# A change to a kernel

A Trainium2 kernel in raw Bass. Each change is traced through the code before it is run; then its result is given, and at the end why.

## The inputs

From the reference program:

~~~python
D_MODEL = 1024
BATCH = 1
SEQ = 256
DEPTH = 1
HEAD_DIM = 64
SWA_HEADS = 4
SWA_KV_HEADS = 2
SWA_WINDOW = 128
SWA_BLOCK = 128
MOBA_HEADS = 4
MOBA_BLOCK = 256
MOBA_TOPK = 3
MOBA_QCHUNK = 64
DN_HEADS = 4
DN_HEAD_DIM = 128
DN_CONV = 4
DN_CHUNK = 64
D_FF = 2816
FFN_CONV = 3
NORM_EPS = 1e-6
NEG_INF = -1e30
SWA_Q = SWA_HEADS * HEAD_DIM
SWA_KV = SWA_KV_HEADS * HEAD_DIM
MOBA_W = MOBA_HEADS * HEAD_DIM
DN_W = DN_HEADS * DN_HEAD_DIM
MIX_WIDTH = SWA_Q + MOBA_W + DN_W
IN_SPLIT_SIZES = (SWA_Q, SWA_KV, SWA_KV, MOBA_W, MOBA_W, MOBA_W, 3 * DN_W, DN_W, DN_HEADS, DN_HEADS)
IN_WIDTH = SWA_Q + 2 * SWA_KV + 3 * MOBA_W + 4 * DN_W + 2 * DN_HEADS
DEPTH_2 = 2
CHUNK = 64
N_A = DEPTH_2 // 2
N_B = DEPTH_2 - N_A
GMLP_BLOCK = 128
GATE_DIM = 2 * D_MODEL
A_GROUPS = 8
A_GROUP_DIM = GATE_DIM // A_GROUPS
B_HEADS = 8
QK_NOPE = 128
QK_ROPE = 64
V_HEAD = 128
Q_LORA = 384
KV_LORA = 256
ROPE_THETA = 10000.0
Q_BLOCK = 128
D_FF_2 = 4 * D_MODEL
EPS = 1e-6
def setup_inputs(seed=0):
    out = dict(first_inputs(seed))
    for name, value in second_inputs(seed + 1).items():
        if name != "x":
            out[name + "_2"] = value
    return out
def setup_inputs(seed=0):
    import zlib
    import numpy as np
    out = dict(_drawn_inputs(seed))
    spreads = {}
    factors = {'ffn_conv_b': 3.253,
     'a_ln_v_g_2': 7.473,
     'a_ln_v_b_2': 8.0,
     'b_q_norm_g_2': 8.0,
     'kv_src_norm_g_2': 7.498,
     'kv_a_norm_g_2': 6.149}
    for name, (base, spread) in spreads.items():
        noise = np.random.default_rng([zlib.crc32(name.encode()), seed]).standard_normal(out[name].shape)
        drawn = base * np.exp(spread * noise) if base else spread * noise
        out[name] = __import__('jax').numpy.asarray(drawn.astype(out[name].dtype))
    for name, factor in factors.items():
        out[name] = (out[name] * factor).astype(out[name].dtype)
    return out
~~~

## The kernel

This version passes the check below. Parts that the changes do not touch are left out, as marked.

~~~python
import math
from contextlib import ExitStack
import concourse.bass as bass
from concourse import mybir
ALU = mybir.AluOpType
ACT = mybir.ActivationFunctionType
F32 = mybir.dt.float32
F32R = mybir.dt.float32r
I32 = mybir.dt.int32
AX_X = mybir.AxisListType.X
P = 128
S = 256
TB = S // P
# ... lines 14 to 21 left out
PERIOD = 6
EPS = 1e-6
ROOM = 17300
HD = 64
NH = 4
# ... lines 27 to 33 stand in the diff
FT1 = FF1 // P
GATE = 2048
TWO_PI = 2.0 * math.pi
C1 = 6.28125
C2 = 0.0019350051879882812
# ... lines 39 to 44 left out
T_ID, T_TRI, T_BLK, T_NEG, T_LEV = 0, 128, 256, 384, 512
T_MLA = T_LEV + LEVELS * P
# ... lines 47 to 49 left out
def build(nc, I, out, stages):
    ctx = ExitStack()
    with ctx:
# ... lines 53 to 68 left out
        ident = sb("ident", [P, P])
# ... lines 70 to 74 left out
        banks = ctx.enter_context(nc.psum_tensor("ps", [P, 8, 512], F32))
        ps = [banks[:, b, :] for b in range(8)]
# ... lines 77 to 188 left out
        def split_lo(dve, u, i=0):
# ... lines 190 to 198 left out
            else:
                nc.vector.tensor_tensor(w_lo[:, s, 0:n], raw[:, r, 0:n], w_hi[:, s, 0:n].bitcast(F32),
                                        ALU.subtract).then_inc(lo_ready, 1)
# ... lines 202 to 208 left out
        def half_split_lo(dve, u, h):
            dve.wait_ge(hi_ready if h else half_hi, u + 1)
            nc.vector.tensor_tensor(k_half(w_lo[:, u, :], h), k_half(raw[:, u, :], h), k_half(w_hi[:, u, :], h).bitcast(F32),
                                    ALU.subtract).then_inc(lo_ready if h else half_lo, 1)
        def half_of_split_lo(dve, u, h):
            s, r = u % SPL, u % RAW
            dve.wait_ge(hi_ready, u + 1)
            nc.vector.tensor_tensor(k_half(w_lo[:, s, :], h), k_half(raw[:, r, :], h), k_half(w_hi[:, s, :], h).bitcast(F32),
                                    ALU.subtract).then_inc(lo_ready if h else half_lo, 1)
# ... lines 218 to 233 left out
        def features(o, w, c, act, k, wait=None):
# ... lines 235 to 239 left out
        def tokens(o, w, c, act, k, tb, wait=None):
# ... lines 241 to 260 left out
        def start_act_dmas(act):
            act.dma_start(ident[:], I["table"][:, T_ID:T_ID + P]).then_inc(id_in, 16)
# ... lines 263 to 280 left out
        def start_pe(pe):
# ... lines 282 to 285 left out
            pe.transpose(W[3][:, 197:285], pstage[0:88, 2, :], ident[0:88, 0:88]).then_inc(par_tr, 1)
        def gain_pe(pe):
            pe.wait_ge(id_in, 16)
            pe.wait_ge(g_in, 16)
            pe.transpose(W[3][:, 0:KT], pstage[0:KT, 0, :], ident[0:KT, 0:KT]).then_inc(par_tr, 1)
        def gain_act(act):
            act.wait_ge(par_tr, 1)
            nc.scalar.copy(par[:, 0:KT], W[3][:, 0:KT]).then_inc(par_ok, 1)
        def start_act(act):
            act.wait_ge(par_tr, 2)
            nc.scalar.copy(par[:, KT:NPAR], W[3][:, KT:NPAR]).then_inc(par_ok, 1)
# ... lines 297 to 384 left out
        def norm_hi(act, n, gain):
# ... lines 386 to 389 left out
            for t in range(KT):
# ... lines 391 to 394 left out
                if gain is None:
                    nc.scalar.copy(hT_hi[:, t, :], turned(n, t)).then_inc(n_hi, 1)
                else:
                    nc.scalar.mul(hT_hi[:, t, :], turned(n, t), par[:, gain + t:gain + t + 1]).then_inc(n_hi, 1)
        def norm_lo(dve, n, gain, tiles=range(KT)):
            for t in tiles:
                dve.wait_ge(n_hi, n_hi_count[n] + t + 1)
                if gain is None:
                    nc.vector.tensor_tensor(hT_lo[:, t, :], turned(n, t), hT_hi[:, t, :].bitcast(F32),
                                            ALU.subtract).then_inc(n_lo, 1)
                else:
                    nc.vector.scalar_tensor_tensor(hT_lo[:, t, :], turned(n, t), par[:, gain + t:gain + t + 1],
                                                   hT_hi[:, t, :].bitcast(F32), ALU.mult, ALU.subtract).then_inc(n_lo, 1)
# ... lines 408 to 456 left out
        def block_turn(pe, n, h, tb):
            pe.wait_ge(x_done, 4 * (n - 1) + 2 * tb + h + 1)
            for i in range(8 * h + 4 * tb, 8 * h + 4 * tb + 4):
# ... lines 460 to 462 left out
                pe.transpose(block_at(i), X[:, tb, t * P:(t + 1) * P], ident[:]).then_inc(n_tr, 1)
# ... lines 464 to 468 left out
        def block_lo(dve, n, gain, i0, i1):
            for i in range(i0, i1):
                t, tb = BLOCKS[i]
                dve.wait_ge(n_hi, n_hi_count[n] + i + 1)
                nc.vector.scalar_tensor_tensor(hT_lo[:, t, tb * P:(tb + 1) * P], block_at(i), par[:, gain + t:gain + t + 1],
                                               hT_hi[:, t, tb * P:(tb + 1) * P].bitcast(F32), ALU.mult, ALU.subtract).then_inc(n_lo, 1)
# ... lines 475 to 563 left out
        def up(o, u, wait=None):
            w = weights(u, KT)
            for t in range(PAIR):
                mm = features(o[:, t * S:(t + 1) * S], w, slice(t * P, (t + 1) * P), HT, KT, wait if t == 0 else None)
# ... lines 568 to 686 left out
        def plain_act(act, f, per, func, n, extra=None):
            def step(j, m, u, i):
# ... lines 689 to 691 left out
                last = isinstance(j, int) and j == f.pairs - 1
# ... lines 693 to 695 left out
                nc.scalar.copy(act_hi[:, m, :], act_f[:, m, :]).then_inc(f.hi, 1)
# ... lines 697 to 706 left out
        def plain_dve(dve, f, per, factor, n, extra=None):
            def step(j, m, u, i):
# ... lines 709 to 712 left out
                nc.vector.tensor_tensor(tiles2(act_tmp, m), W[m][:].rearrange("p (t s) -> p t s", t=PAIR),
                                        rrow.unsqueeze(1).to_broadcast([P, PAIR, S]), ALU.mult).then_inc(f.r, 1)
# ... lines 715 to 719 left out
                last = isinstance(j, int) and j == f.pairs - 1
# ... lines 721 to 723 left out
                nc.vector.tensor_tensor(act_lo[:, m, :], act_f[:, m, :], act_hi[:, m, :].bitcast(F32),
                                        ALU.subtract).then_inc(f.lo, 1)
# ... lines 726 to 761 left out
        def mlp_act(act, f, n, extra=None):
            def step(j, m, u, i):
                first = isinstance(j, int) and j == 0
                last = isinstance(j, int) and j == f.pairs - 1
# ... lines 766 to 769 left out
                else:
                    act.wait_ge(f.f, f.base + j)
                    nc.scalar.copy(tiles2(act_tmp, m % 3), banks[:, b:b + 2, S:2 * S]).then_inc(f.t, 1)
# ... lines 773 to 775 left out
                nc.scalar.copy(act_hi[:, m % 3, :], act_f[:, m % 3, :]).then_inc(f.hi, 1)
# ... lines 777 to 785 left out
        def mlp_dve(dve, f, n, extra=None):
            def step(j, m, u, i):
                first = isinstance(j, int) and j == 0
                last = isinstance(j, int) and j == f.pairs - 1
# ... lines 790 to 802 left out
                nc.vector.tensor_tensor(act_lo[:, m % 3, :], act_f[:, m % 3, :], act_hi[:, m % 3, :].bitcast(F32),
                                        ALU.subtract).then_inc(f.lo, 1)
# ... lines 805 to 826 left out
        def ffn_pe(pe, f, n):
            def first_step(u):
# ... lines 829 to 835 left out
                features(W[2][:, S:2 * S], w, slice(P, 2 * P), HT, KT).then_inc(unit_used, 1)
            def step(j, m, u, i):
                one = isinstance(j, int) and j == 1
                last = isinstance(j, int) and j == f.pairs - 1
# ... lines 840 to 856 left out
        def ffn_act(act, f):
# ... lines 858 to 876 left out
            def ending(j, m, u):
# ... lines 878 to 891 left out
                for t in range(PAIR):
                    c = slice(t * S, (t + 1) * S)
                    act.wait_ge(f.f, j + 1 + t)
                    nc.scalar.copy(act_hi[:, m, c], g[:, c]).then_inc(f.hi, 1)
            act.wait_ge(par_ok, 2)
            act.wait_ge(row_ps, 1)
            nc.scalar.copy(rrow, ACC[3][:, 0:S]).then_inc(row_sb, 1)
            step(0, 0, f.u0, 0)
            each_pair(act, f, 2, step, lambda j: f.u0 + 3 * j - 1, ending)
        def ffn_dve(dve, f):
            def step(j, m, u, i):
                first = isinstance(j, int) and j == 0
                for half in range(2):
                    bank, y = scaled[:, 2 * m + half, :], act_tmp[:, 2 * m + half, :]
                    z = tiles2(scaled, 2 * m + half)
                    if first:
                        dve.wait_ge(unit_used, u + half + 1 + i * PERIOD)
                        nc.vector.tensor_tensor(z, W[2 * half][:].rearrange("p (t s) -> p t s", t=PAIR),
                                                rrow.unsqueeze(1).to_broadcast([P, PAIR, S]), ALU.mult).then_inc(f.r, 1)
                    else:
# ... lines 912 to 914 left out
                        nc.vector.tensor_tensor(z, z, rrow.unsqueeze(1).to_broadcast([P, PAIR, S]), ALU.mult).then_inc(f.r, 1)
# ... lines 916 to 933 left out
                nc.vector.tensor_tensor(act_lo[:, m, :], act_f[:, m, :], act_hi[:, m, :].bitcast(F32),
                                        ALU.subtract).then_inc(f.lo, 1)
                if not first:
                    split_lo(dve, u + 5, i)
            def ending(j, m, u):
                y, z, g = act_tmp[:, 2 * m:2 * m + 2, :], scaled[:, 2 * m:2 * m + 2, :], act_f[:, m, :]
                def products(half, tiles):
                    dve.wait_ge(unit_used, u + half + 1)
                    for t in tiles:
                        c = slice(t.start * S, t.stop * S)
                        n = t.stop - t.start
                        nc.vector.tensor_tensor(z[:, half, c].rearrange("p (t s) -> p t s", t=n),
                                                W[2 * half][:, c].rearrange("p (t s) -> p t s", t=n),
                                                rrow.unsqueeze(1).to_broadcast([P, n, S]), ALU.mult).then_inc(f.r, 1)
# ... lines 948 to 968 left out
                for t in range(PAIR):
                    c = slice(t * S, (t + 1) * S)
                    dve.wait_ge(f.hi, j + 1 + t)
                    nc.vector.tensor_tensor(act_lo[:, m, c], g[:, c], act_hi[:, m, c].bitcast(F32), ALU.subtract).then_inc(f.lo, 1)
# ... lines 973 to 1042 left out
        def gmlp_ws_pe(pe, n):
# ... lines 1044 to 1046 left out
            pe.transpose(ACC[2][:, 0:2 * GT], lnr[0:2 * GT, :], ident[0:2 * GT, 0:2 * GT]).then_inc(s_wt, 1)
        def gmlp_ws_dve(dve, n):
# ... lines 1049 to 1055 left out
            nc.vector.memset(wsT[CH:P, :, 0:CH], 0.0).then_inc(s_wz, 1)
# ... lines 1057 to 1127 left out
        def gmlp_act(act, n, f):
            u0 = first_unit["gmlp"]
            act.wait_ge(n_rstd, TB * n + TB)
            for q in range(4):
                split_hi(act, u0 + 2 * q + 3)
                if q == 3:
                    act.wait_ge(row_ps, 2)
                    nc.scalar.copy(rrow, ACC[0][:, 0:S]).then_inc(row_sb, 1)
# ... lines 1136 to 1224 left out
        def at_turn(pe, gr):
# ... lines 1226 to 1228 left out
            for kb in range(gr.tb + 1):
                for h in range(NH):
                    tr = pe.transpose(turn_bank(gr, kb)[:, h * P:(h + 1) * P], pr[:, h, kb * P:(kb + 1) * P], ident[:])
                tr.then_inc(a_t, 1)
# ... lines 1233 to 1241 left out
        def at_max(dve, gr):
# ... lines 1243 to 1245 left out
            for b in range(gr.tb + 1):
                h0, h1 = heads_of(gr, b)
                dve.wait_ge(a_s, gr.nb0 + b + 1)
                bank = score_bank(gr, b)[:].rearrange("p (h k) -> p h k", k=gr.n)
# ... lines 1250 to 1269 left out
        def at_norm(dve, gr):
# ... lines 1271 to 1279 left out
            nc.vector.tensor_tensor(pr, pr, m[:, 20:24].unsqueeze(2).to_broadcast([P, NH, gr.n]), ALU.mult).then_inc(a_p, 1)
        def at_copy(act, gr):
            if gr.g >= 1:
                act.wait_ge(a_o, gr.g)
            for kb in range(gr.tb + 1):
                act.wait_ge(a_t, gr.nb0 + kb + 1)
                nc.scalar.copy(PT[:, kb, :, :], turn_bank(gr, kb)[:].rearrange("p (h q) -> p h q", h=NH)).then_inc(a_pt, 1)
        def at_hi(act, gr):
            act.wait_ge(a_o, gr.g + 1)
            dst, src = gr.where["out"](hT_hi, out_bank(gr))
            nc.scalar.copy(dst, src).then_inc(a_oh, 1)
        def at_lo(dve, gr):
# ... lines 1292 to 1294 left out
            nc.vector.tensor_tensor(lo, src, hi.bitcast(F32), ALU.subtract).then_inc(a_ol, 1)
        def at_keep(act, gr, x):
            act.wait_ge(a_o, gr.g + 1)
            dst, src = gr.where["out"](x, out_bank(gr))
            nc.scalar.copy(dst, src).then_inc(a_ol, 1)
# ... lines 1300 to 1325 left out
        Q_BANKS = ((W[2], W[3]), (ACC[0], ACC[1]), (ACC[2], W[0]), (ACC[3], W[2]))
# ... lines 1327 to 1380 left out
        def queries_pe(g, u):
# ... lines 1382 to 1385 left out
            features(b1[:, 0:S], w, slice(256, 384), cqT, 3).then_inc(unit_used, 1)
# ... lines 1387 to 1394 left out
        def mla_pe(pe, n, gs):
# ... lines 1396 to 1410 left out
            features(W[2][:, S:2 * S], w, slice(P, 2 * P), HT, KT).then_inc(unit_used, 1)
# ... lines 1412 to 1469 left out
        def mla_act(act, n, gs):
# ... lines 1471 to 1482 left out
            nc.scalar.copy(rkv, W[3][:, 0:S]).then_inc(row_sb, 1)
# ... lines 1484 to 1491 left out
            def queries(g):
                act.wait_ge(unit_used, u0 + (5, 6, 8, 9)[g])
                nc.scalar.copy(qnT[:, 2 * g:2 * g + 2, :], Q_BANKS[g][0][:].rearrange("p (h s) -> p h s", h=2)).then_inc(m_qn, 1)
# ... lines 1495 to 1562 left out
        def mla_dve(dve, n, gs):
            u0 = first_unit["mla"]
            def rope(g):
                bank = Q_BANKS[g][1]
# ... lines 1567 to 1570 left out
                for c in range(0, P, ROPE // 2):
                    src, to = slice(c, c + ROPE // 2), slice(c ^ ROPE // 2, (c ^ ROPE // 2) + ROPE // 2)
                    nc.vector.tensor_tensor(b[to], bank[src, 0:S], sinT[src], ALU.mult).then_inc(m_rp, 1)
                nc.vector.tensor_tensor(a, bank[:, 0:S], cosT, ALU.mult).then_inc(m_rp, 1)
                dve.wait_ge(m_rp, 5 * g + 5)
                nc.vector.tensor_tensor(qpe[:, g, :], a, b, ALU.subtract).then_inc(m_rq, 1)
            def keys(g):
                dve.wait_ge(unit_used, u0 + (4, 7)[g])
                for b in range(2):
                    h = 4 * g + 2 * b
                    nc.vector.tensor_tensor(knT[:, h:h + 2, :], KEY_BANKS[g][b][:].rearrange("p (h s) -> p h s", h=2),
                                            rkv.unsqueeze(1).to_broadcast([P, 2, S]), ALU.mult).then_inc(m_kev, 1)
            def latent_lo(dst, bank, t, gain, done):
                dve.wait_ge(m_chi, done)
                nc.vector.scalar_tensor_tensor(dst[1][:, t, :], bank, par[:, gain + t:gain + t + 1],
                                               dst[0][:, t, :].bitcast(F32), ALU.mult, ALU.subtract).then_inc(m_clo, 1)
# ... lines 1587 to 1649 left out
        Lm, Em, Dm, Ym = (cut(G8, P) for _ in range(4))
        msk = cut(3 + LEVELS, P)
# ... lines 1652 to 1655 left out
        un, wTm, orow, At = Dm, Lm, Lm, Ym
        EM = rows[:].rearrange("p (g e) -> p g e", g=G8)
# ... lines 1658 to 1672 left out
        gcl = small(2, G8)
        eg, egd, egl, bg = (small(G8) for _ in range(4))
        ss, sse, ri = small(G8), small(G8), small(G8)
        oss, ose, ori, qeps = small(G8), small(G8), small(G8), small(G8)
# ... lines 1677 to 1681 left out
        v_o, v_y, v_m, v_e, v_u, v_d, v_dc = (sem(f"v_{x}") for x in ("o", "y", "m", "e", "u", "d", "dc"))
# ... lines 1683 to 1685 left out
        f_sq, f_ss, f_se, f_ri, f_o, f_tr, f_hi, f_lo, f_zd = (sem(f"f_{x}") for x in ("sq", "ss", "se", "ri", "o", "tr", "hi", "lo", "zd"))
        def four(bank):
            return bank[:].rearrange("p (h e) -> p h e", h=NH)
        def per_head(x, tb, n=P):
            return x[:, tb * NH:(tb + 1) * NH].unsqueeze(2).to_broadcast([P, NH, n])
        def gs_(tb):
            return slice(tb * NH, (tb + 1) * NH)
# ... lines 1693 to 1699 stand in the diff
                for tb in range(TB):
                    def q(h, tb=tb, kind=kind):
                        t = h // 2 if kind else h % 2
                        return [(qbT if kind else qaT)[:, t, tb * P:(tb + 1) * P]]
# ... lines 1704 to 1709 left out
                    where = {"psum": lambda bank, h: bank[h % 2 * HD:(h % 2 + 1) * HD, h // 2 * P:(h // 2 + 1) * P],
                             "out": lambda x, bank, tb=tb, kind=kind: (x[:, 2 * kind:2 * kind + 2, tb * P:(tb + 1) * P],
                                                                       bank[:, 0:S].rearrange("p (t q) -> p t q", t=2))}
                    gr = add_group(Group(tb, q, k, v, HD ** -0.5, bias, None if kind else sinkb, where, 1))
# ... lines 1714 to 1720 stand in the diff
        KEYS = (ps[4], ps[5])
        YE = (ps[2], ps[3])
        DT = (ps[4], ps[5])
        def mix_pool(pool, n):
            start_norm_pool(pool)
            pool.wait_ge(landed[ZB % RAW], landed_at[ZB])
            pool.dma_start(msk, I["table"][:, T_TRI:T_MLA].rearrange("p (a b) -> p a b", b=P)).then_inc(d_in, 16)
# ... lines 1728 to 1737 left out
            nc.gpsimd.tensor_tensor(ri, sse, mhalf[:, 0:G8], ALU.pow).then_inc(d_ri, 1)
            pool.wait_ge(d_qa, 2)
            rows_load(pool, 0, post_rows["mix"])
            for tb in range(TB):
                pool.wait_ge(f_se, tb + 1)
                nc.gpsimd.tensor_tensor(ori[:, gs_(tb)], ose[:, gs_(tb)], mhalf[:, 0:NH], ALU.pow).then_inc(f_ri, 1)
        def mix_pe(pe, n, ready, gs):
# ... lines 1745 to 1747 left out
            def feature_half(k, bank, t):
                if t == 0:
                    unit_in(k)
                mm = features(bank[:, t * S:(t + 1) * S], weights(u0 + k, KT), slice(t * P, (t + 1) * P), HT, KT)
                if t:
                    mm.then_inc(unit_used, 1)
            def token_half(k, bank, tb):
                if tb == 0:
                    unit_in(k)
                mm = tokens(bank[:, tb * UC:(tb + 1) * UC], weights(u0 + k, KT), slice(0, UC), HT, KT, tb)
                if tb:
                    mm.then_inc(unit_used, 1)
            def rows_out(bank, x, tb, done):
                for h in range(NH):
                    tr = pe.transpose(bank[:, h * P:(h + 1) * P], x[:, h, tb * P:(tb + 1) * P], ident[:])
                tr.then_inc(done, 1)
            def turn(bank, x, tb, done):
                for h, g, hs in heads(tb):
                    tr = pe.transpose(bank[:, hs], x[:, g, :], ident[:])
                tr.then_inc(done, 1)
            def products(bank, a, b, tb, done):
                for h, g, hs in heads(tb):
                    mm = nc.tensor.matmul(bank[:, hs], a[:, g, :], b[:, g, :], start=True, stop=True)
                mm.then_inc(done, 1)
# ... lines 1772 to 1794 left out
            nc.tensor.matmul(ps[2][:, 0:G8], msk[:, 0, :], gr, start=True, stop=True)
            nc.tensor.matmul(ps[2][:, G8:2 * G8], msk[:, 1, :], gr, start=True, stop=True).then_inc(d_gm, 1)
            token_half(VB, ps[0], 1)
            for tb in range(TB):
                if tb:
                    pe.wait_ge(d_gc, 1)
                for h, g, hs in heads(tb):
                    mm = nc.tensor.matmul(ps[3 - tb][:, hs], gr[:, g:g + 1].to_broadcast([P, P]), msk[:, 0, :], start=True, stop=True)
                mm.then_inc(d_gm, 1)
            for tb in range(TB):
                pe.wait_ge(d_kt, tb + 1)
                turn(KEYS[tb], ktok, tb, d_t2)
# ... lines 1807 to 1809 left out
            features(ps[1][:, 0:S], weights(u0 + KAVA, KT), slice(0, P), HT, KT)
            for tb in range(TB):
                mm = tokens(ps[1][:, S + tb * P:S + (tb + 1) * P], weights(u0 + KAVA, KT), slice(P, 2 * P), HT, KT, tb)
# ... lines 1813 to 1821 left out
            pe.wait_ge(e_p, 4)
            up(ps[0], u0 + QA)
            at_out(pe, gs[0])
            def level_first(tb):
                pe.wait_ge(v_o, tb + 1)
# ... lines 1827 to 1843 stand in the diff
            feature_half(Q0, ps[1], 0)
            level_front(1)
            pe.wait_ge(e_p, 6)
            pe.wait_ge(a_ol, gs[0].g + 1)
            at_scores(pe, gs[1])
            feature_half(Q0, ps[1], 1)
            level_back(1)
            feature_half(Q1, ps[0], 0)
            level_front(2)
# ... lines 1853 to 1855 left out
            level_back(2)
# ... lines 1857 to 1859 left out
            level_front(3)
            feature_half(V0, ps[1], 1)
            level_back(3)
# ... lines 1863 to 1865 left out
            level_front(4)
# ... lines 1867 to 1869 left out
            level_back(4)
# ... lines 1871 to 1874 left out
            level_front(5)
            token_half(Z1, ps[1], 1)
            pe.wait_ge(d_c, 36)
            pe.wait_ge(d_si, 4)
            rows_out(ps[0], vT, 0, d_vr)
            level_back(5)
            pe.wait_ge(e_p, 7)
# ... lines 1882 to 1888 stand in the diff
                mm.then_inc(d_qk, 1)
            def query_sums(tb):
# ... lines 1891 to 1906 stand in the diff
            products(ps[1], kbg, Em, 1, u_p)
            def state_in():
                products(ps[2], kdec, un, 0, c_k)
            def state_w():
                for h, g, hs in heads(1):
# ... lines 1912 to 1922 left out
            def out_part(k, r, t, tb, h, first=False, last=False):
                w = weights(u0 + k, PAIR)
                return mm3(ACC[2 * tb + h][:], [x[:, 2 * r + t, tb * P:(tb + 1) * P] for x in HT],
                           [x[:, t, h * 512:(h + 1) * 512] for x in w], first, last)
# ... lines 1927 to 1940 left out
            turn(DT[0], At, 0, d_at)
            pe.wait_ge(d_qa, 2)
            turn(DT[1], At, 1, d_at)
# ... lines 1944 to 1968 left out
            for tb in range(TB):
# ... lines 1970 to 1977 left out
                for h in range(2):
                    for t in range(PAIR):
                        mm = out_part(O0 + 3, 3, t, tb, h, last=t == PAIR - 1)
# ... lines 1981 to 1996 left out
        def mix_act(act, n, gs):
            u0 = first_unit["mix"]
            def first_taps(m, split=True):
                k, bank, x, t0, c0 = CONVS[m]
                act.wait_ge(unit_used, u0 + k + 1)
                for t in range(PAIR):
                    c = CONV_D + 3 * 12 + c0 + t
                    nc.scalar.mul(x[:, t0 + t, :], bank[:, t * S:(t + 1) * S], par[:, c:c + 1]).then_inc(d_t, 1)
                if split:
                    split_hi(act, u0 + k + 3)
            def silu(x, m):
# ... lines 2008 to 2016 stand in the diff
            start_act(act)
            first_taps(0, False)
            split_hi(act, u0 + QB + 3)
            split_hi(act, u0 + K0 + 3)
# ... lines 2021 to 2024 left out
            for tb in range(TB):
                nc.scalar.copy(ba[:, tb, :], ps[2 + tb][:, UC:UC + 8])
            for tb in range(TB):
                z = nc.scalar.copy(zs[:, tb, 0:UC], ps[2 + tb][:, 0:UC])
            z.then_inc(e_p, 1)
            for tb in range(TB):
                act.wait_ge(d_kr, tb + 1)
                nc.scalar.activation(Lm[:, gs_(tb), :], four(KEYS[tb]), ACT.Square).then_inc(d_sq, 1)
# ... lines 2033 to 2043 left out
            for e in range(2):
                hs = slice(e * HD, (e + 1) * HD)
                last = nc.scalar.copy(kz[hs, :, e, :], ps[1][hs, :].rearrange("p (t s) -> p t s", t=2))
            last.then_inc(e_p, 1)
            split_hi(act, u0 + KB + 3)
            act.wait_ge(d_gm, 1)
            nc.scalar.copy(gcl.rearrange("p a b -> p (a b)"), ps[2][:, 0:16]).then_inc(d_gc, 1)
# ... lines 2051 to 2055 left out
            nc.scalar.copy(vb, ps[0][:].rearrange("p (b c) -> p b c", b=TB)).then_inc(e_p, 1)
            for tb in range(TB):
                act.wait_ge(d_t2, tb + 1)
                nc.scalar.copy(kT[:, :, tb * P:(tb + 1) * P], four(KEYS[tb])).then_inc(d_kn, 1)
            for tb in range(TB):
                act.wait_ge(d_di, NH * (tb + 1))
                nc.scalar.activation(EM[:, gs_(tb), :], EM[:, gs_(tb), :], ACT.Exp, scale=-1.0).then_inc(d_ed, 1)
# ... lines 2063 to 2065 left out
            nc.scalar.activation(eG, four(ps[2]), ACT.Exp).then_inc(d_es, 1)
            at_scale(act, gs[0])
            act.wait_ge(unit_used, u0 + KAVA + 1)
            nc.scalar.copy(kaZ[0:HD, 0, :], ps[1][0:HD, 0:S])
            nc.scalar.copy(kaZ[HD:P, 1, :], ps[1][HD:P, 0:S])
            nc.scalar.copy(va, ps[1][:, S:2 * S].rearrange("p (b c) -> p b c", b=TB)).then_inc(e_p, 1)
# ... lines 2072 to 2074 left out
            nc.scalar.copy(qaT, ps[0][:].rearrange("p (t s) -> p t s", t=2)).then_inc(e_p, 1)
# ... lines 2076 to 2096 left out
            lower_copies(4)
            act.wait_ge(d_si, 3)
            nc.scalar.activation(sqT, qT, ACT.Square).then_inc(d_si, 1)
            act.wait_ge(unit_used, u0 + Z1 + 1)
            nc.scalar.copy(zs[:, :, UC:2 * UC], ps[1][:].rearrange("p (b c) -> p b c", b=TB)).then_inc(e_p, 1)
# ... lines 2102 to 2107 stand in the diff
                act.wait_ge(u_p, tb + 1)
                nc.scalar.copy(un[:, gs_(tb), :], four(YE[tb])).then_inc(u_c, 1)
            act.wait_ge(u_p, 3)
            nc.scalar.copy(wTm[:, gs_(1), :], four(ps[1])).then_inc(u_c, 1)
            at_keep(act, gs[3], oT)
            act.wait_ge(d_at, 1)
            nc.scalar.copy(At[:, gs_(0), :], four(DT[0])).then_inc(d_ac, 1)
            act.wait_ge(a_ol, gs[3].g + 1)
            nc.scalar.copy(hT_hi[:, 0:4, :], oT).then_inc(a_split, 1)
            act.wait_ge(d_at, 2)
            nc.scalar.copy(At[:, gs_(1), :], four(DT[1])).then_inc(d_ac, 1)
            for tb in range(TB):
                act.wait_ge(c_o, tb + 1)
                nc.scalar.activation(osq[:, gs_(tb), :], four(ps[tb]), ACT.Square).then_inc(f_sq, 1)
            split_hi(act, u0 + Z1 + 3)
            for tb in range(TB):
                act.wait_ge(f_tr, tb + 1)
                nc.scalar.copy(hT_hi[:, 4:8, tb * P:(tb + 1) * P], four(ps[2 + tb])).then_inc(f_hi, 1)
# ... lines 2126 to 2131 stand in the diff
                return x.unsqueeze(1).to_broadcast([P, TB, NH])
            count = [0]
            def chained(ins):
                count[0] += 1
                ins.then_inc(d_ch, 1)
                dve.wait_ge(d_ch, count[0])
            def other_taps(m):
                k, bank, x, t0, c0 = CONVS[m]
                dve.wait_ge(d_t, 2 * m + 2)
                for back in (1, 2, 3):
                    for t in range(PAIR):
                        if back > 1:
                            dve.wait_ge(d_c, 6 * m + 2 * (back - 2) + t + 1)
                        c = CONV_D + (3 - back) * 12 + c0 + t
                        ys = x[:, t0 + t, back:S]
# ... lines 2147 to 2159 stand in the diff
            split_lo(dve, u0 + K0 + 3)
            split_lo(dve, u0 + K1 + 3)
            dve.wait_ge(e_p, 2)
            dve.wait_ge(d_in, 80)
            chained(nc.vector.tensor_tensor(tt, ba[:, :, NH:8], bc(dtb), ALU.add))
            nc.vector.scalar_tensor_tensor(ab, tt, -1.0, tt, ALU.mult, ALU.max).then_inc(d_ab, 1)
            for tb in range(TB):
                dve.wait_ge(d_sq, tb + 1)
                nc.vector.tensor_reduce(ss[:, gs_(tb)], Lm[:, gs_(tb), :], AX_X, ALU.add).then_inc(d_ss, 1)
# ... lines 2169 to 2176 left out
            for tb in range(TB):
                nc.vector.tensor_tensor(ktok[:, gs_(tb), :], four(KEYS[tb]), per_head(ri, tb), ALU.mult).then_inc(d_kt, 1)
# ... lines 2179 to 2181 left out
            nc.vector.tensor_tensor(egd, gcl[:, 1, :], gcl[:, 0, :], ALU.subtract).then_inc(d_ab, 1)
            dve.wait_ge(d_gc, 2)
            chained(nc.vector.tensor_tensor(bg, be, eg, ALU.mult))
            for tb in range(TB):
                dve.wait_ge(d_gm, tb + 2)
                for h, g, hs in heads(tb):
                    nc.vector.scalar_tensor_tensor(EM[:, g, :], ps[3 - tb][:, hs], gcl[:, 0, g:g + 1], msk[:, 2, :],
                                                   ALU.subtract, ALU.add).then_inc(d_di, 1)
# ... lines 2190 to 2193 left out
            nc.vector.tensor_tensor(kbg[:, gs_(1), :], ktok[:, gs_(1), :], per_head(bg, 1), ALU.mult).then_inc(d_kt, 1)
            at_recip(dve, gs[0])
            for tb in range(TB):
                dve.wait_ge(d_ed, tb + 1)
                dve.wait_ge(d_kk, tb + 1)
                for h, g, hs in heads(tb):
                    last = nc.vector.scalar_tensor_tensor(Lm[:, g, :], KEYS[tb][:, hs], be[:, g:g + 1], EM[:, g, :],
                                                          ALU.mult, ALU.mult)
                last.then_inc(d_la, 1)
# ... lines 2203 to 2212 stand in the diff
            upper(1)
            other_taps(2)
            at_recip(dve, gs[1])
            split_lo(dve, u0 + Q0 + 3)
            masked(2)
            upper(2)
# ... lines 2219 to 2221 left out
            masked(3)
            at_recip(dve, gs[2])
            upper(3)
            other_taps(4)
            split_lo(dve, u0 + V0 + 3)
            masked(4)
            upper(4)
# ... lines 2229 to 2231 left out
            masked(5)
            at_recip(dve, gs[3])
            def values(tb):
                dve.wait_ge(d_vr, tb + 1)
                nc.vector.tensor_tensor(vtok[:, gs_(tb), :], four(ps[tb]), per_head(be, tb), ALU.mult).then_inc(d_vt, 1)
            def keys():
                dve.wait_ge(d_gc, 3)
                dve.wait_ge(d_vr, TB)
                nc.vector.tensor_tensor(kdec[:, gs_(0), :], ktok[:, gs_(0), :], per_head(egl, 0), ALU.mult).then_inc(d_kd, 1)
            def queries(tb):
                dve.wait_ge(d_qk, tb + 1)
                for h, g, hs in heads(tb):
                    last = nc.vector.tensor_tensor(At[:, g, :], DT[tb][:, hs], EM[:, g, :], ALU.mult)
                last.then_inc(d_qa, 1)
            def decayed():
                x = qT[:, :, P:S]
                dve.wait_ge(d_es, 1)
                dve.wait_ge(d_si, 5)
                nc.vector.tensor_tensor(x, x, eG, ALU.mult).then_inc(d_qd, 1)
# ... lines 2251 to 2259 stand in the diff
                zt = zs[:, tb, :].rearrange("p (h e) -> p h e", h=NH)
                dve.wait_ge(d_si, 6)
                nc.vector.tensor_tensor(zt, zt, dnr[:].unsqueeze(1).to_broadcast([P, NH, DN]), ALU.mult).then_inc(f_zd, 1)
            def new_values():
                dve.wait_ge(c_w, 1)
                dve.wait_ge(u_c, 2)
                nc.vector.tensor_tensor(un[:, gs_(1), :], un[:, gs_(1), :], four(ps[3]), ALU.subtract).then_inc(c_v, 1)
            def state():
                dve.wait_ge(c_k, 1)
                nc.vector.tensor_copy(St, four(ps[2])).then_inc(c_s, 1)
            def squares(tb):
                dve.wait_ge(f_sq, tb + 1)
                nc.vector.tensor_reduce(oss[:, gs_(tb)], osq[:, gs_(tb), :], AX_X, ALU.add).then_inc(f_ss, 1)
                dve.wait_ge(f_ss, tb + 1)
                dve.wait_ge(d_qa, 3)
                nc.vector.scalar_tensor_tensor(ose[:, gs_(tb)], oss[:, gs_(tb)], 1.0 / DN, qeps[:, gs_(tb)], ALU.mult,
                                               ALU.add).then_inc(f_se, 1)
            def rows_dve(tb):
                zt = zs[:, tb, :].rearrange("p (h e) -> p h e", h=NH)
                dve.wait_ge(f_ri, tb + 1)
                nc.vector.tensor_tensor(orow[:, gs_(tb), :], four(ps[tb]), per_head(ori, tb), ALU.mult).then_inc(f_o, 1)
                dve.wait_ge(f_o, 2 * tb + 1)
                dve.wait_ge(f_zd, tb + 1)
                nc.vector.tensor_tensor(orow[:, gs_(tb), :], orow[:, gs_(tb), :], zt, ALU.mult).then_inc(f_o, 1)
            def low_rows(tb):
                dve.wait_ge(f_hi, tb + 1)
                nc.vector.tensor_tensor(hT_lo[:, 4:8, tb * P:(tb + 1) * P], four(ps[2 + tb]),
                                        hT_hi[:, 4:8, tb * P:(tb + 1) * P].bitcast(F32), ALU.subtract).then_inc(f_lo, 1)
# ... lines 2288 to 2290 left out
            nc.vector.tensor_scalar(qeps, ps[6][:, 0:8 * G8:8], EPS * DN, EPS * EPS * DN, ALU.mult, ALU.add).then_inc(d_qa, 1)
            new_values()
            dve.wait_ge(a_split, 1)
            nc.vector.tensor_tensor(hT_lo[:, 0:4, :], oT, hT_hi[:, 0:4, :].bitcast(F32), ALU.subtract).then_inc(a_split, 1)
# ... lines 2295 to 2459 left out
def constants():
    import numpy as np
    i = np.arange(P)
    low = i[None, :] <= i[:, None]
    t = np.zeros((P, T_ALL), np.float32)
    t[:, T_ID:T_ID + P] = np.eye(P)
    t[:, T_TRI:T_TRI + P] = low.T
    t[:, T_BLK:T_BLK + P] = 1.0
    t[:, T_NEG:T_NEG + P] = np.where(low, 0.0, 1e30)
    for lv in range(LEVELS):
# ... lines 2470 to 2476 stand in the diff
    t[:, T_INV] = np.float32(10000.0) ** (-(2 * f).astype(np.float32) / np.float32(ROPE))
    t[:, T_SGN] = np.where(np.arange(P) // (ROPE // 2) % 2 == 0, -1.0, 1.0)
    t[:, T_SEL:T_SEL + P] = i[:, None] % ROPE == i[None, :] % ROPE
    slopes = 2.0 ** (-8.0 * np.arange(1, 2 * NH + 1) / (2 * NH))
    rel = (q - k).astype(np.float32)
    bias = np.zeros((P, 2, NH, S), np.float32)
    for kind in range(2):
        for h in range(NH):
            ok = (rel >= 0) & ((rel < 128) | (kind == 1))
            bias[:, kind, h] = np.where(ok, -np.float32(slopes[2 * h + kind]) * rel, -1e30)
# ... lines 2487 to 2507 left out
~~~

## The check

Each version is built for the chip and then run in the instruction-level simulator with its race detector on. The run must end, and the outputs must be finite and agree with the reference within bounds. A version can fail by a data race, a semaphore race, a deadlock, NaN or inf, wrong values, a read of memory that it has not written, or a refusal by the build. The simulator fills memory that was never written with NaN and refuses most reads of bytes that still belong to an earlier tile.

## Change 1, to the kernel above

~~~diff
--- before.py
+++ after.py
@@ -27,7 +27,7 @@
 DN = 128
 CH = 64
 G8 = TB * NH
-LEVELS = 7
+LEVELS = 6
 MH = 8
 ROPE = 64
 FF1 = 2816
@@ -1693,7 +1693,17 @@
         def heads(tb):
             return [(h, tb * NH + h, slice(h * P, (h + 1) * P)) for h in range(NH)]
         def level_mask(lv):
-            return msk[:, 3 + lv, :].unsqueeze(1).to_broadcast([P, NH, P])
+            if lv == 0:
+                return msk[:, 3, :].unsqueeze(1).to_broadcast([P, NH, P])
+            return msk[:, 3 + lv, 0:CH].unsqueeze(1).to_broadcast([P, NH, CH])
+        dm = Dm.rearrange("p g e -> p (g e)")
+        Dc = dm[:, 0:512].rearrange("p (t e) -> p t e", t=NH)
+        Ec = dm[:, 512:1024].rearrange("p (g e) -> p g e", g=G8)
+        Yc = Ym[:, 0:4, :].rearrange("p g e -> p (g e)").rearrange("p (c t e) -> p c t e", c=2, t=NH)
+        HALF = (slice(0, CH), slice(CH, P))
+        TILES = [(t, c, j) for t in range(NH) for c, j in ((0, 0), (1, 1), (0, 1), (1, 0))]
+        def quarter(bank):
+            return bank[:, 0:NH * CH].rearrange("p (t e) -> p t e", t=NH)
         def mix_groups():
             out = []
             for kind in (1, 0):
@@ -1714,7 +1724,7 @@
                     gr.banks = ((ps[6], ps[7]), (ps[6], ps[7]), ps[7])
                     out.append(gr)
             return out
-        LAST = LEVELS - 1
+        LAST = LEVELS
         QB, K0, K1, ZB, KB, VB, KAVA, QA, Q0, Q1, V0, V1, Z1, O0 = range(14)
         CONVS = ((K0, ps[1], kT, 0, 4), (K1, ps[0], kT, 2, 6), (Q0, ps[1], qT, 0, 0), (Q1, ps[0], qT, 2, 2),
                  (V0, ps[1], vT, 0, 8), (V1, ps[0], vT, 2, 10))
@@ -1827,17 +1837,42 @@
                 if tb == 0:
                     pe.wait_ge(d_es, 1)
                 turn(YE[tb], Ym, tb, v_y)
+            def turn_compact(lv):
+                pe.wait_ge(v_u, 2 * lv)
+                for t in range(NH):
+                    tr = pe.transpose(DT[0][:, t * P:(t + 1) * P], Ec[:, 2 * t:2 * t + 2, :].rearrange("p g e -> p (g e)"), ident[:])
+                tr.then_inc(v_d, 1)
             def level_front(lv):
-                for tb in range(TB):
-                    pe.wait_ge(v_u, 2 * (lv - 1) + tb + 1)
-                    turn(DT[tb], Em, tb, v_d)
-                for tb in range(TB):
-                    products(YE[tb], Lm, Em, tb, v_y)
+                turn_compact(lv)
+                for t, c, j in TILES:
+                    mm = nc.tensor.matmul(YE[c][HALF[j], t * CH:(t + 1) * CH], Lm[HALF[c], 2 * t + j, HALF[c]], Ec[HALF[c], 2 * t + j, :],
+                                          start=True, stop=True)
+                    if t == NH - 1 and (c, j) in ((0, 1), (1, 0)):
+                        mm.then_inc(v_y, 1)
             def level_back(lv):
-                for tb in range(TB):
-                    pe.wait_ge(v_m, 2 * (lv - 1) + tb + 1)
-                    pe.wait_ge(v_dc, 2 * (lv - 1) + tb + 1)
-                    products(YE[tb], Dm, Ym, tb, v_e)
+                pe.wait_ge(v_m, 2 * lv)
+                pe.wait_ge(v_dc, lv)
+                for t, c, j in TILES:
+                    mm = nc.tensor.matmul(YE[j][HALF[c], t * CH:(t + 1) * CH], Dc[HALF[j], t, HALF[c]], Yc[HALF[j], c, t, :],
+                                          start=True, stop=True)
+                    if t == NH - 1 and (c, j) in ((0, 1), (1, 0)):
+                        mm.then_inc(v_e, 1)
+            def last_front():
+                turn_compact(LAST)
+                for t in range(NH):
+                    for j in range(2):
+                        mm = nc.tensor.matmul(YE[1][HALF[j], t * CH:(t + 1) * CH], Lm[HALF[1], 2 * t + j, HALF[0]],
+                                              Ec[HALF[1], 2 * t + j, :], start=True, stop=True)
+                mm.then_inc(v_y, 1)
+            def last_back():
+                pe.wait_ge(v_m, 2 * LAST - 1)
+                pe.wait_ge(v_dc, LAST)
+                for t in range(NH):
+                    for j in range(2):
+                        mm = nc.tensor.matmul(YE[j][HALF[0], t * CH:(t + 1) * CH], Dc[HALF[j], t, HALF[0]], Yc[HALF[j], 0, t, :],
+                                              start=True, stop=True)
+                        if t == NH - 1:
+                            mm.then_inc(v_e, 1)
             for tb in range(TB):
                 level_first(tb)
             pe.wait_ge(e_p, 5)
@@ -1882,7 +1917,7 @@
             rows_out(ps[1], vT, 1, d_vr)
             at_turn(pe, gs[3])
             def query_keys(tb):
-                pe.wait_ge(v_dc, 2 * LAST - 1 + tb)
+                pe.wait_ge(v_dc, LAST)
                 for h, g, hs in heads(tb):
                     mm = nc.tensor.matmul(DT[tb][:, hs], qT[:, h, tb * P:(tb + 1) * P], kT[:, h, tb * P:(tb + 1) * P],
                                           start=True, stop=True)
@@ -1891,16 +1926,17 @@
                 for h, g, hs in heads(tb):
                     mm = nc.tensor.matmul(ps[6][:, 8 * g:8 * g + 8], sqT[:, h, tb * P:(tb + 1) * P], onec[:], start=True, stop=True)
                 return mm
-            level_front(LAST)
+            last_front()
             for tb in range(TB):
                 query_keys(tb)
-            level_back(LAST)
+            last_back()
             pe.wait_ge(d_si, 5)
             pe.wait_ge(a_pt, gs[3].nb0 + gs[3].tb + 1)
             query_sums(0)
             query_sums(1).then_inc(d_qk, 1)
-            for tb in range(TB):
-                pe.wait_ge(v_u, 2 * LAST + 1 + tb)
+            pe.wait_ge(v_u, 2 * LAST + 2)
+            pe.wait_ge(v_dc, LAST + 1)
+            for tb in range(TB):
                 pe.wait_ge(d_vt, tb + 1)
                 products(YE[tb], Em, vtok, tb, u_p)
             pe.wait_ge(d_kt, TB + 1)
@@ -2008,9 +2044,12 @@
                 act.wait_ge(d_c, 6 * m + 6)
                 nc.scalar.activation(x, x, ACT.Silu).then_inc(d_si, 1)
             def lower_copies(lv):
-                for tb in range(TB):
-                    act.wait_ge(v_d, 2 * lv + tb + 1)
-                    nc.scalar.copy(Dm[:, gs_(tb), :], four(DT[tb])).then_inc(v_dc, 1)
+                act.wait_ge(v_d, lv + 1)
+                nc.scalar.copy(Dc, four(DT[0])).then_inc(v_dc, 1)
+            def whole_copies():
+                for c in range(2):
+                    last = nc.scalar.copy(Em[HALF[c], :, HALF[c]], Ec[HALF[c], :, :])
+                last.then_inc(v_dc, 1)
             act.wait_ge(unit_used, u0 + QB + 1)
             nc.scalar.copy(qbT, ps[0][:].rearrange("p (t s) -> p t s", t=2)).then_inc(e_p, 1)
             nc.scalar.activation(stat[:, 15:16], stat[:, 0:1], ACT.Silu)
@@ -2102,6 +2141,7 @@
             at_scale(act, gs[3])
             at_copy(act, gs[3])
             lower_copies(LAST - 1)
+            whole_copies()
             act.wait_ge(e_p, 7)
             nc.scalar.activation(zs, zs, ACT.Silu).then_inc(d_si, 1)
             for tb in range(TB):
@@ -2126,6 +2166,7 @@
                 split_hi(act, u0 + O0 + 3 + tb)
         def mix_dve(dve, n, gs):
             u0 = first_unit["mix"]
+            nc.vector.memset(Em[HALF[1], :, HALF[0]], 0.0)
             nc.vector.memset(kaZ, 0.0)
             nc.vector.memset(kbZ, 0.0).then_inc(d_z, 1)
             def bc(x):
@@ -2147,13 +2188,21 @@
                         nc.vector.scalar_tensor_tensor(ys, bank[:, t * S:(t + 1) * S - back], par[:, c:c + 1], ys,
                                                        ALU.mult, ALU.add).then_inc(d_c, 1)
             def masked(lv):
-                for tb in range(TB):
-                    dve.wait_ge(v_y, 2 * lv + tb + 1)
-                    nc.vector.tensor_tensor(Ym[:, gs_(tb), :], four(YE[tb]), level_mask(lv), ALU.mult).then_inc(v_m, 1)
+                for c in range(2):
+                    dve.wait_ge(v_y, 2 * lv + c + 1)
+                    nc.vector.tensor_tensor(Yc[:, c, :, :], quarter(YE[c]), level_mask(lv), ALU.mult).then_inc(v_m, 1)
             def upper(lv):
-                for tb in range(TB):
-                    dve.wait_ge(v_e, 2 * (lv - 1) + tb + 1)
-                    nc.vector.tensor_tensor(Em[:, gs_(tb), :], Em[:, gs_(tb), :], four(YE[tb]), ALU.subtract).then_inc(v_u, 1)
+                for j in range(2):
+                    e = Ec.rearrange("p (t j) e -> p t j e", j=2)[:, :, j, :]
+                    dve.wait_ge(v_e, 2 * (lv - 1) + j + 1)
+                    nc.vector.tensor_tensor(e, e, quarter(YE[j]), ALU.subtract).then_inc(v_u, 1)
+            def last_masked():
+                dve.wait_ge(v_y, 2 * LAST + 1)
+                nc.vector.tensor_copy(Yc[:, 0, :, :], quarter(YE[1])).then_inc(v_m, 1)
+            def last_upper():
+                for j in range(2):
+                    dve.wait_ge(v_e, 2 * (LAST - 1) + j + 1)
+                    nc.vector.tensor_scalar(Em[HALF[0], j::2, HALF[1]], quarter(YE[j])[HALF[0]], -1.0, None, ALU.mult).then_inc(v_u, 1)
             other_taps(0)
             split_lo(dve, u0 + QB + 3)
             other_taps(1)
@@ -2203,10 +2252,12 @@
                 dve.wait_ge(d_la, tb + 1)
                 nc.vector.tensor_tensor(Ym[:, gs_(tb), :], Lm[:, gs_(tb), :], level_mask(0), ALU.mult).then_inc(v_o, 1)
             split_lo(dve, u0 + KAVA + 3)
-            idb = ident[:].unsqueeze(1).to_broadcast([P, NH, P])
             for tb in range(TB):
                 dve.wait_ge(v_y, tb + 1)
-                nc.vector.tensor_tensor(Em[:, gs_(tb), :], idb, four(YE[tb]), ALU.subtract).then_inc(v_u, 1)
+                for c in range(2):
+                    idb = ident[HALF[c], HALF[c]].unsqueeze(1).to_broadcast([CH, NH, CH])
+                    unit_less = nc.vector.tensor_tensor(Ec[HALF[c], gs_(tb), :], idb, four(YE[tb])[HALF[c], :, HALF[c]], ALU.subtract)
+                unit_less.then_inc(v_u, 1)
             split_lo(dve, u0 + QA + 3)
             masked(1)
             at_max(dve, gs[1])
@@ -2251,9 +2302,9 @@
             values(0)
             upper(5)
             values(1)
-            masked(LAST)
+            last_masked()
             keys()
-            upper(LAST)
+            last_upper()
             queries(0)
             queries(1)
             for tb in range(TB):
@@ -2470,7 +2521,8 @@
         b = 1 << lv
         r, c = i[:, None] // b, i[None, :] // b
         below = (r % 2 == 1) & (c == r - 1)
-        t[:, T_LEV + lv * P:T_LEV + (lv + 1) * P] = below.T if lv else below
+        within = below[0:CH, 0:CH].T
+        t[:, T_LEV + lv * P:T_LEV + (lv + 1) * P] = np.tile(within, (2, 2)) if lv else below
     q, k = i[:, None], np.arange(S)[None, :] - P
     t[:, T_MLA:T_MLA + S] = np.where(k // CH <= q // CH, 0.0, -1e30)
     f = np.arange(P) % (ROPE // 2)
~~~

### Trace

1. Hunks in order.
 - `LEVELS` goes from 7 to 6, so `T_MLA` and `msk` shrink.
 - `level_mask` is narrowed. New views are `Dc` and `Ec` over `Dm`, `Yc` over `Ym`, `HALF`, `TILES` and `quarter`. `LAST = LEVELS`.
 - PE: `turn_compact` goes into DT[0]=ps[4]. `level_front`, `level_back`, `last_front` and `last_back` use YE=(ps[2],ps[3]) with v_y, v_e and v_d.
 - PE: `query_keys` waits v_dc at LAST. The final products wait v_u at 2*LAST+2 and v_dc at LAST+1.
 - ACT: `lower_copies` is one copy per level, and `whole_copies` writes the diagonal halves of Em.
 - DVE: a memset of one Em quadrant, `masked`, `upper`, `last_masked`, `last_upper`, and the level-0 seed into Ec.
 - Host: masks are tiled 2x2 from a 64x64 block.

2. Mask table. T_LEV=512 and T_MLA=512+6*128=1280. The DMA covers `T_TRI:T_MLA`=1152 columns, which is 9 slices of 128, and `cut(3 + LEVELS, P)` gives 9. The highest index used is 3+5=8. The sixth level needs no mask, because `last_masked` copies. This closes.

3. Layout. `dm` is 1024 wide: Dc takes 0:512 and Ec takes 512:1024 as 8 groups of 64. Ec[c*64+r, g, e] holds diagonal block c of group g. Transposing `Ec[:, 2 * t:2 * t + 2, :]` puts group 2t+j, column e on partition j*64+e, so Dc[HALF[j], t, HALF[c]] is block c transposed for group 2t+j. In `level_front`, Lm[HALF[c],2t+j,HALF[c]] and Ec[HALF[c],2t+j,:] share their partitions. The output goes to YE[c][HALF[j]], and DVE stores it as Yc[HALF[j],c,t,:]. `level_back` contracts over HALF[j] and writes YE[j][HALF[c]], matching Ec's c-by-partition layout. The algebra is consistent.

4. Could two row tiles meet in one PSUM bank? The Trainium skill (PSUM page) says that different row tiles may not write one bank at once. In the front, row tile c writes only YE[c]. In the back, row tile j writes only YE[j]. Front and back are separated through v_y and v_m. For `last_front`, only row tile 1 writes YE[1]. No such collision.

5. Level 0. `level_first` gives v_y=1,2. DVE seeds Ec for tb=0,1 with two halves each, giving v_u=1,2. Operands start at partition 0 together or at partition 64 together. PE at lv=1 waits v_u>=2, so both seeds are present. The last op of each tb carries the increment, and VectorE is a strict FIFO.

6. Counts over the levels. v_u: 2, then +2 for each of levels 1 to 5, giving 12; `turn_compact(6)` waits for 12; `last_upper` brings 14 = 2*LAST+2. v_m: 10 after level 5, and `last_masked` gives 11 = 2*LAST-1. v_y: 12 after level 5, then 13 = 2*LAST+1. v_e: 10, then 11 and 12. v_d: 6. v_dc: `lower_copies(0..5)` gives 6 and `whole_copies` 7; some of the calls lie in left-out lines, but the printed `lower_copies(4)` and `lower_copies(LAST - 1)` fit that sequence. No wait is out of reach.

7. Does v_y in `level_front` mark completed banks? For t=3 the order in `TILES` is (c,j) = (0,0), (1,1), (0,1), (1,0). The bank is YE[c]. The third matmul, (0,1), is the last into YE[0] and increments v_y to 2*lv+1. The fourth, (1,0), is the last into YE[1] and gives 2*lv+2. `masked` waits `2 * lv + c + 1` for bank c. At lv=1 that is 3 for YE[0] and 4 for YE[1]. MATMULs complete in program order, so this closes.

8. Does v_e in `level_back` mark completed banks too? The bank is now YE[j], while the increment condition is the same `(c, j) in ((0, 1), (1, 0))`. At lv=1, t=3:
 - (0,0) writes YE[0][0:64,192:256].
 - (1,1) writes YE[1][64:128,192:256].
 - (0,1) writes YE[1][0:64,192:256] and raises v_e to 1.
 - (1,0) writes YE[0][64:128,192:256] and raises v_e to 2.
 So the first increment says that YE[1] is complete, and the second that YE[0] is.

9. The reader is `upper`: `dve.wait_ge(v_e, 2 * (lv - 1) + j + 1)` and then `quarter(YE[j])`. For j=0, lv=1 the wait is v_e>=1, and the read covers YE[0] on all 128 partitions, columns 0:256. The matmul (1,0) at t=3 writes YE[0][64:128,192:256], and its completion is signalled only by v_e=2. Is there another order? DVE's earlier waits on PE, on v_y in `masked` and on a_s in `at_max`, precede the back. PE's matmul (1,0) waits on nothing from DVE after v_m. FIFO order on PE places (1,0) after (0,1), the wrong side of the signal. Nothing orders the write before the read. It is a conflicting access to the same bytes, and the same bank and quadrant, for which the skill's PSUM page describes PSUM_COLLISION.

10. Is it repeated or cured later? At lv=5 the j=0 wait is v_e>=9 and the last YE[0] write signals 10, the same gap. For j=1 the wait is for the second increment, which covers YE[1] with room to spare. The fault is therefore on j=0 at every level 1 to 5.

11. `last_back` has j innermost: at t=3, j=0 writes YE[0] and signals 11, then j=1 signals 12. `last_upper` waits 11 for j=0 and 12 for j=1. That order is right. The tensor_scalar reads PSUM on partitions 0:64 and writes Em there, which is legal for VectorE.

12. DT[0] and Dc reuse. `turn_compact(lv+1)` waits for v_u of level lv, which follows `level_back(lv)` and its v_dc>=lv, so ps[4] has been read. ACT overwrites Dc only after v_d, which follows both upper steps of the preceding level, so PE's reads of Dc are over. `query_keys` waits v_dc>=6 before overwriting ps[4].

13. Em's first writers are the DVE memset of the lower-left quadrant, `whole_copies` for the diagonal blocks and `last_upper` for the upper-right. All four quadrants are covered. PE waits v_u>=14 and v_dc>=7 before reading them. `un` overwrites Dm only after u_p, and Ec's readers have ended by then. Whether Em's bytes have an earlier reader at the memset lies in left-out lines.

14. Ranking: masks, layout, counts and the last level hold up. The swapped completion order in `level_back` against `upper` is present on every schedule as an unordered pair, first at level 1, and the race detector should stop there before any value is compared. The forecast is a data race on ps[2] between the final PE matmul and the DVE subtraction.

Verdict before the run: it fails with a data race (chance of passing: 4 in 100).

### Result

The version failed with a data race.

~~~text
PsumBankConflict: PSUM bank conflict (core 0): DVE READ(ps) and the earlier PE WRITE(ps) both use PSUM bank 2, partitions 64-95, and nothing orders them: the earlier instruction is PE instruction #591 and engine DVE is only synchronized with PE instructions through #590.
Prior Instruction I-4322 :  PE Matmult out=[dt.float32@ps_set+263360:[[4096, 64], [1, 64]]] in=[dt.float32@union_set+14016:[[17300, 64], [1, 64]], dt.float32@union_set+12992:[[17300, 64], [1, 64]]] start_tensor_calc=True stop_tensor_calc=True tile_size=(64, 64) tile_position=(0, 64)  update:S[v_e]++1
Current Instruction I-2181 : DVE TensorTensor wait:S[v_e]>=1 out=[dt.float32@union_set+13056:[[17300, 128], [128, 4], [1, 64]]] in=[dt.float32@union_set+13056:[[17300, 128], [128, 4], [1, 64]], dt.float32@ps_set+1024:[[4096, 128], [1, 256]]] op=AluOpType.subtract  update:S[v_u]++1
~~~

## Trying a fix

Steps 8 and 9 found it. PE #591 at ps_set+263360 is `level_back`'s (1,0) tile: partition 64, bank 2, column 192, signalled by the second `v_e` increment. DVE's `upper(1)` reads ps_set+1024 after `v_e`>=1, which only #590 on YE[1] supplies. YE[0] must finish first.

~~~diff
--- before.py
+++ after.py
@@ -1853,5 +1853,5 @@
                 pe.wait_ge(v_m, 2 * lv)
                 pe.wait_ge(v_dc, lv)
-                for t, c, j in TILES:
+                for t, j, c in TILES:
                     mm = nc.tensor.matmul(YE[j][HALF[c], t * CH:(t + 1) * CH], Dc[HALF[j], t, HALF[c]], Yc[HALF[j], c, t, :],
                                           start=True, stop=True)
~~~

With j unpacked before c, the third tile at t=3 ends YE[0] and the fourth ends YE[1], which is what both waits of `upper` expect at levels 1 to 5. The same four products are issued, row tile j still writes only YE[j], and no count changes. The early memset of Em and other left-out users of the shared space could still hide a second fault; the printed waits for the last level hold. Chance of passing: 85 in 100.

The patched version passed the check.

The run confirms the reordered tile list: the check passes, with no second fault behind the first; the patched version was not run on a chip. It cures the fault by making the last write to `YE[0]` carry the first increment and the last write to `YE[1]` the second, as the waits of `upper` assume. No wait or instruction is added, nothing of the change is given up, and the printed lines show no other place to mend: `level_front` and `last_back` already signal in reader order.

## Why change 1 failed

The deciding rule comes from the code and the message: a wait covers PE's matmuls only up to the one whose increment meets it, and a later matmul in the queue is not covered. Before the change, `products(YE[tb], ...)` filled one bank at a time and raised `v_e` after each, in the order in which `upper` reads them.

A chip is exposed too (not run): the Trainium skill's PSUM page describes a TensorE write meeting a VectorE read in one bank and quadrant as `PSUM_COLLISION` with wrong data, and a read ahead of the write would take stale values.

The trace in hindsight. The forecast of a data race was right, by the real cause; steps 8 and 9 decided it and hold. Recounted: the j=0 waits run from 1 at level 1 to 9 at level 5, while the last `YE[0]` writes signal 2 to 10; `v_u` reaches 14, `v_m` 11, `v_y` 13, `v_e` 12 and `v_dc` 7. Step 6 relied on partly unprinted `lower_copies` calls, and step 13 left open an earlier user of Em's bytes at the memset. The patched version, which differs in one line, settles both for the check; it leaves the chip unsettled.

To carry over. When matmuls for several PSUM banks are interleaved, and above all when one tile list serves two loops with different bank indices, list for each loop which bank every increment completes. Compare that order with the bank each reader's wait value assumes.
